# A change to a kernel

A Trainium2 kernel in Tile for eight cores. Each change is traced through the code before it is run; then its result is given, and at the end why.

## The inputs

From the reference program:

~~~python
D_MODEL = 1024
BATCH = 1
SEQ = 128
DEPTH = 1
DEC_BATCH = 1
DEC_SEQ = 512
PAST_LEN = 128
GRID_W = 64
FFT_GROUPS = 4
FFT_GC = 128
FFT_W = FFT_GROUPS * FFT_GC
SGU_GROUPS = 4
SGU_GC = 128
SGU_W = SGU_GROUPS * SGU_GC
SGU_CHUNK = 128
GLA_H = 4
GLA_DK = 128
GLA_DV = 256
GLA_LR = 16
GLA_GATE_NORM = 16.0
GLA_CHUNK = 64
D_FF = 2816
N_BRANCH = 3
N_ADA = 6
LN_EPS = 1e-5
SPLITS = [FFT_W, SGU_W, SGU_W, GLA_H * GLA_DK, GLA_H * GLA_DK, GLA_H * GLA_DV, GLA_H * GLA_DV, 2 * GLA_LR, N_BRANCH * D_MODEL]
D_IN = sum(SPLITS)
kernel_name = "hybrid_fourier_sgu_gla_diffusion_step"
_first_inputs = setup_float32
_narrow_inputs = setup_float32
~~~

The reference program's inputs, by name, type and shape, before any split over the cores:

~~~text
x_prompt: bfloat16 [1, 128, 1024]
x_sample: bfloat16 [1, 512, 1024]
state_gla: bfloat16 [1, 1, 2, 4, 128, 256]
c: bfloat16 [1, 1024]
c_ctx: bfloat16 [1024]
w_in: bfloat16 [1, 1024, 7712]
b_merge: bfloat16 [1, 3, 1024]
w_fft_out: bfloat16 [1, 512, 1024]
sgu_g: bfloat16 [1, 512]
sgu_ws: bfloat16 [1, 4, 128, 128]
sgu_b: bfloat16 [1, 4, 128]
w_sgu_out: bfloat16 [1, 512, 1024]
gla_w2: bfloat16 [1, 2, 16, 512]
gla_b: bfloat16 [1, 2, 512]
gla_norm_g: bfloat16 [1, 256]
w_gla_out: bfloat16 [1, 1024, 1024]
w_o: bfloat16 [1, 1024, 1024]
ln1_g: bfloat16 [1, 1024]
ln1_b: bfloat16 [1, 1024]
w_ada: bfloat16 [1, 1024, 6144]
b_ada: bfloat16 [1, 6144]
w_up: bfloat16 [1, 1024, 5632]
w_dw: bfloat16 [1, 3, 3, 2816]
b_dw: bfloat16 [1, 2816]
w_down: bfloat16 [1, 2816, 1024]
ln2_g: bfloat16 [1, 1024]
ln2_b: bfloat16 [1, 1024]
~~~

## The kernel

This version passes the check below. Parts that the changes do not touch are left out, as marked.

~~~python
import numpy as np
import concourse.bass as bass
from concourse import mybir
from concourse.libnrt import PhysicalAddress, get_dma_mask_from_physical, logical_to_physical_core_id
ALL = ("core_a", "core_b", "hbm")
PAIR = ("core_a", "core_b")
G8 = [list(range(8))]
BF = mybir.dt.bfloat16
F32 = mybir.dt.float32
A = mybir.AluOpType
ACT = mybir.ActivationFunctionType
EPS = 1e-5
ALPHA = 2.0 ** 0.25
I32 = mybir.dt.int32
def input_shard_spec():
    return {
        "sgu_ws": (None, PAIR, None, None),
        "sgu_b": (None, PAIR, None),
        "sgu_g": (None, ALL),
        "gla_w2": (None, None, None, PAIR),
        "gla_b": (None, None, PAIR),
        "gla_norm_g": (None, "hbm"),
        "state_gla": (None, None, None, PAIR, None, "hbm"),
        "b_merge": (None, None, ALL),
        "w_dw": (None, None, None, ALL),
        "b_dw": (None, ALL),
        "w_down": (None, ALL, None),
    }
# ... lines 29 to 34 left out
    cc = np.zeros((128, 8, 128), np.float32)
# ... lines 36 to 40 left out
    cc[0, 5] = 1.0
# ... lines 42 to 67 left out
def kernel(tc, ins, outs):
# ... lines 69 to 71 left out
    class Ordered:
        def __init__(self, eng):
            self.eng = eng
        def __getattr__(self, name):
            f = getattr(self.eng, name)
            def call(*a, **k):
                return tc.keep_in_program_order(f(*a, **k))
            return call
    v_, s_, g_, t_ = [Ordered(e) for e in (nc.vector, nc.scalar, nc.gpsimd, nc.tensor)]
    cc_np, cs_np, dft_np, dfp_np, rsel_np, oh_np = _consts(b16)
    cc_d = nc.inline_tensor(cc_np.astype(b16), name="c_misc")
# ... lines 83 to 86 left out
    oh_d = nc.inline_tensor(oh_np.astype(b16), name="c_oh")
    xp = ins["x_prompt"]
    xs = ins["x_sample"]
    w_in = ins["w_in"]
    w_ada = ins["w_ada"]
    with tc.sbuf_pool(name="sb", bufs=1) as sb, tc.psum_pool(name="ps", bufs=1) as ps:
        share = dict(
            xt="R10a", rsv="R10a", xn="R10b", ocr="R10b", yr="R10b", hT="R10c", part="R10c",
            dft="R8a", dg="R8a", afr="R5c", h2r0="R5c", ubr="R5d", h2r1="R5d",
            eP0="E0", gel0="E0", eP1="E1", gel1="E1", eN0="E2", gel2="E2", eN1="E3", act0="E3", qT="E4", act1="E4", kT="E5", act2="E5", sm0="sm0", tr="E8", nrm="nrm", ors="E8", rc="E9", mT="E9", fT="E6", afs="E6", o2="E7", ubs="E7",
            w_g0="R2h", w_os0="R2h", w_g1="R2i", w_os1="R2i", w_r="R2j", gb10="R2j", w_f="R2k", gb11="R2k",
            ada1="R4a", ap_="R4a",
            W0="R5a", x1="R5a", W1="R5b", tt="R5b",
            w_q="R2a", xn2="R2a", w_k="R2b", yo="R2b", m1="R2c", rg="R2d", m2="R2d",
            sp="R2e", m3="R2e", junk="R2f", xlo="R2f", S0="R2g", xhi="R2g",
        )
        def T(shape, dt, name):
            return sb.tile(shape, dt, name=name, tag=share.get(name, name))
        def big(name):
            return ps.tile([128, 1024], F32, tag="big", bufs=2, name=name)
        def sm(name, dt=F32):
            return ps.tile([128, 512] if dt == F32 else [128, 1024], dt, tag="sm", bufs=4, name=name)
        pid = nc.sync.partition_id()
        pid_a = nc.scalar.partition_id()
        pair = pid // 2
        half = pid % 2
        def act(out, in_, func, **k):
            return s_.activation(out, in_, func, **k)
        flight = []
        def nosync(r, prev):
            tc.add_manual_dep(r.ins, prev.ins.name, mybir.DependencyInfo(mybir.DependencyClass.NoSync, mybir.DependencyReason.DATA), reason="order")
            return r
        def ld(dst, src, after=None, limit=3.0):
            r = nc.sync.dma_start(out=dst, in_=src)
            n = dst.dtype_size() if hasattr(dst, "dtype_size") else 2
            row = dst.shape[-1] * n
            tot = n
            for e in dst.shape:
                tot *= e
            est = tot / (330.0 if row >= 512 else 180.0) / 1000.0
            dep, ahead = None, 0.0
            for prev, e in reversed(flight):
                if ahead >= limit:
                    dep = prev
                    break
                ahead += e
            for d in (dep, after):
                if d is not None:
                    tc.add_manual_dep(
                        r.ins, d.ins.name,
                        mybir.DependencyInfo(mybir.DependencyClass.Sync, mybir.DependencyReason.DATA), reason="load order")
            flight.append((r, est))
            return r
        def wcols(dst, w, col, n, k0=0, k1=8, **k):
            ld(dst, w[0, 128 * k0:128 * k1, bass.ds(col, n)].rearrange("(k p) c -> p k c", p=128), **k)
        crow = T([16, 128], BF, "crow")
        brow = T([6, 128], BF, "brow")
        xt = T([128, 5, 1024], BF, "xt")
        cst = T([128, 8, 128], BF, "cst")
        ident = cst[:, 0, :]
        ada1 = T([128, 8, 256], BF, "ada1")
        def xload(eng, i):
            eng.dma_start(out=xt[:, i, :], in_=xs[0, 128 * i:128 * i + 128, :] if i < 4 else xp[0, :, :])
        nc.scalar.dma_start(out=crow[0:8, :], in_=ins["c"][0, :].rearrange("(k p) -> k p", p=128))
        nc.scalar.dma_start(out=crow[8:16, :], in_=ins["c_ctx"][:].rearrange("(k p) -> k p", p=128))
        nc.scalar.dma_start(out=cst[:], in_=cc_d[:, :, :])
        xload(nc.sync, 0)
        nc.sync.dma_start(out=ada1[:], in_=w_ada[0, :, bass.ds(pid * 256, 256)].rearrange("(k p) c -> p k c", p=128))
        nc.scalar.dma_start(out=brow[0:2, :], in_=ins["b_ada"][0, bass.ds(pid_a * 256, 256)].rearrange("(q p) -> q p", p=128))
        nc.scalar.dma_start(out=brow[2:6, :], in_=ins["b_ada"][0, bass.ds(pid_a * 512 + 2048, 512)].rearrange("(q p) -> q p", p=128))
        xload(nc.scalar, 1)
        xload(nc.sync, 2)
        xload(nc.scalar, 3)
        xload(nc.sync, 4)
        vrow = T([4, 128], BF, "vrow")
        nc.gpsimd.dma_start(out=vrow[0:3, :], in_=ins["b_merge"][0, :, :])
        nc.gpsimd.dma_start(out=vrow[3:4, :], in_=ins["gla_norm_g"][:, :])
        w_ulr = T([128, 8, 96], BF, "w_ulr")
        ld(w_ulr[:, :, 64:96], w_in[0, :, 4608:4640].rearrange("(k p) c -> p k c", p=128))
        wcols(w_ulr[:, :, 0:64], w_in, pid * 64 + 512, 64)
        w2t = T([128, 256], BF, "w2t")
        g_.memset(w2t[64:128, :], 0.0)
        nc.gpsimd.dma_start(out=w2t[64:80, 0:128], in_=ins["gla_w2"][0, 0, :, :])
        nc.gpsimd.dma_start(out=w2t[80:96, 128:256], in_=ins["gla_w2"][0, 1, :, :])
        nc.gpsimd.dma_start(out=w2t[96:97, :], in_=ins["gla_b"][0, :, :].rearrange("(o d) k -> o (d k)", o=1))
        w_k = T([128, 8, 128], BF, "w_k")
        wcols(w_k[:], w_in, pair * 128 + 2048, 128)
        w_vv = T([128, 8, 192], BF, "w_vv")
        wcols(w_vv[:, :, 64:192], w_in, pid * 128 + 2560, 128)
        wcols(w_vv[:, :, 0:64], w_in, pid * 64 + 1024, 64)
        w_q = T([128, 8, 128], BF, "w_q")
        wcols(w_q[:], w_in, pair * 128 + 1536, 128)
        s0 = T([128, 2, 128], BF, "s0")
        ld(s0[:], ins["state_gla"][0, 0, :, 0, :, :].rearrange("d k v -> k d v"))
        w_r = T([128, 8, 128], BF, "w_r")
        wcols(w_r[:], w_in, pid * 128 + 3584, 128)
# ... lines 183 to 209 left out
        w_o = T([128, 1024], BF, "w_o")
        ld(w_o[:], ins["w_o"][0, bass.ds(pid * 128, 128), :])
        w_fo = T([128, 4, 128], BF, "w_fo")
        w_so = T([128, 4, 128], BF, "w_so")
        w_go = T([128, 8, 128], BF, "w_go")
        for nm, t, j in (("w_sgu_out", w_so, 4), ("w_fft_out", w_fo, 4), ("w_gla_out", w_go, 8)):
            ld(t[:], ins[nm][0, :, bass.ds(pid * 128, 128)].rearrange("(p j) c -> p j c", j=j))
        xo = T([80, 1024], BF, "xo")
        ld(xo[0:64, :], xs[0, :, :].rearrange("(i s j) d -> s i j d", i=4, s=8)[bass.ds(pid, 1)].rearrange("o i j d -> (o i) j d"))
        ld(xo[64:80, :], xp[0, bass.ds(pid * 16, 16), :])
        rsel = T([128, 5, 80], BF, "rsel")
        ld(rsel[:], rsel_d[:, :, :])
        CT = (128, 128, 96)
        one_t = T([128, 1], BF, "one_t")
        v_.memset(one_t[:], 1.0)
        eps_t = T([128, 1], F32, "eps_t")
        v_.memset(eps_t[:], EPS)
        mhalf = T([128, 20], F32, "mhalf")
        v_.memset(mhalf[:], -0.5)
        def rsqrt_act(dst, var):
            act(dst, var, ACT.Abs_reciprocal_sqrt, bias=eps_t[0:var.shape[0], :])
        def rsqrt_pool(dst, src, pre=1.0):
            v_.tensor_scalar(dst, src, pre, EPS, A.mult, A.add)
            g_.tensor_tensor(dst, dst, mhalf[:, 0:dst.shape[1]], A.pow)
        def wide(name, use_big=False):
            if use_big:
                return [(big(name), 0, 640)]
            return [(sm(name + "a"), 0, 512), (sm(name + "b"), 512, 640)]
        def part_of(p, a, b):
            for t, c0, c1 in p:
                if c0 <= a and b <= c1:
                    return t[:, a - c0:b - c0]
            raise AssertionError
        def each(p, f):
            for t, c0, c1 in p:
                f(t[:, 0:c1 - c0], slice(c0, c1))
        def send(col, d, s, sem, **kw):
            inc = col.remote_dma_broadcast_einops(d, s, remote_sem=sem, **kw)
            tc.keep_in_program_order(col.last_trigger)
            return inc
        def exchange(pairs, stream=None, **kw):
            with tc.collective(replica_groups=G8, shared_outs=[d for d, _ in pairs], sems=len(pairs), stream=stream) as col:
                for (d, s), sem in zip(pairs, col.sems):
                    inc = send(col, d, s, sem, **kw)
                    col.wait_inc(sem, inc, acquire=[d])
        ce = T([16, 128], F32, "ce")
        act(ce[:], crow[:], ACT.Tanh, scale=0.5)
        warm = T([128, 1], F32, "warm")
        act(warm[:], eps_t[:], ACT.Abs_reciprocal_sqrt)
        csl = T([16, 128], BF, "csl")
        v_.tensor_scalar(ce[:], ce[:], 0.5, 0.5, A.mult, A.add)
        v_.tensor_mul(csl[:], ce[:], crow[:])
        pt = sm("pt", BF)
        t_.transpose(pt[:, 0:16], csl[:], ident[0:16, 0:16])
        condT = T([128, 16], BF, "condT")
        v_.tensor_copy(condT[:], pt[:, 0:16])
        t_.transpose(pt[:, 16:22], brow[:], ident[0:6, 0:6])
        bT = T([128, 6], F32, "bT")
        cview = condT[:].rearrange("p (c k) -> p k c", c=2)
        def mods_mm(adat, nq, name):
            pm = sm("pm_" + name)
            pmv = pm[:, 0:2 * nq].rearrange("p (q c) -> p q c", c=2)
            for q in range(nq):
                for k in range(8):
                    t_.matmul(pmv[:, q, :], lhsT=adat[:, k, 128 * q:128 * q + 128], rhs=cview[:, k, :], start=(k == 0), stop=(k == 7))
            return pmv
        def mods_add(pmv, nq, boff, name):
            mo = T([128, nq, 2], F32, "mo_" + name)
            v_.tensor_tensor(mo[:], pmv, bT[:, boff:boff + nq].unsqueeze(2).to_broadcast([128, nq, 2]), A.add)
            return mo
        hT = T([128, 8, 640], BF, "hT")
        xn = T([128, 5, 1024], BF, "xn")
        st0 = T([128, 5, 2, 6], F32, "st0")
        mv0 = T([128, 5, 2], F32, "mv0")
        rs0 = T([128, 5], F32, "rs0")
        sm0 = T([128, 2], F32, "sm0")
        junk = T([128, 1024], BF, "junk")
        def stat0(i):
            for h in range(2):
                v_.bn_stats(st0[:, i, h, :], xt[:, i, 512 * h:512 * h + 512])
            v_.bn_aggr(mv0[:, i, :], st0[:, i].rearrange("p a b -> p (a b)"))
        pm1 = mods_mm(ada1, 2, "1")
        pv = sm("pv", BF)
        t_.transpose(pv[:, 0:4], vrow[:], ident[0:4, 0:4])
        vecT = T([128, 4], F32, "vecT")
        stat0(0)
        act(junk[:], xt[:, 1, :], ACT.Square, accum_out=sm0[:, 1:2], scale=1.0 / 32)
        act(junk[:], xt[:, 1, :], ACT.Copy, accum_out=sm0[:, 0:1], scale=1.0 / 1024)
        v_.tensor_copy(bT[:], pt[:, 16:22])
        mo1 = mods_add(pm1, 2, 0, "1")
        v_.tensor_scalar_mul(vecT[:], pv[:, 0:4], 0.5)
        rm1 = T([128, 16, 2], F32, "rm1")
        exchange([(rm1[:], mo1[:])], repeat="R p q c -> S p (R q) c")
        nb0 = T([128, 2], F32, "nb0")
        def neg(i):
            v_.scalar_tensor_tensor(nb0[:, i:i + 1], mv0[:, i, 0:1], -1.0, rs0[:, i:i + 1], A.mult, A.mult)
        def norm_act(i):
            act(xn[:, i, :], xt[:, i, :], ACT.Identity, scale=rs0[:, i:i + 1], bias=nb0[:, i:i + 1])
        def norm_dve(i):
            v_.tensor_scalar(xn[:, i, :], xt[:, i, :], mv0[:, i, 0:1], rs0[:, i:i + 1], A.subtract, A.mult)
        rsqrt_act(rs0[:, 0:1], mv0[:, 0, 1:2])
        stat0(2)
        v_.tensor_copy(mv0[:, 1, 0:1], sm0[:, 0:1])
        v_.tensor_tensor(mv0[:, 1, 1:2], sm0[:, 0:1], sm0[:, 0:1], A.mult)
        neg(0)
        v_.tensor_tensor(mv0[:, 1, 1:2], sm0[:, 1:2], mv0[:, 1, 1:2], A.subtract)
        rsqrt_act(rs0[:, 1:2], mv0[:, 1, 1:2])
        norm_act(0)
        stat0(3)
        rsqrt_act(rs0[:, 2:3], mv0[:, 2, 1:2])
        neg(1)
        norm_act(1)
        stat0(4)
        norm_dve(2)
        rsqrt_act(rs0[:, 3:4], mv0[:, 3, 1:2])
        rsqrt_act(rs0[:, 4:5], mv0[:, 4, 1:2])
        norm_dve(3)
        norm_dve(4)
        sc1 = T([128, 8, 2], F32, "sc1")
        v_.tensor_scalar_add(sc1[:], rm1[:, 8:16, :], 1.0)
        def pmm(p, w, n, k0, k1):
            for k in range(k0, k1):
                for a, b in ((0, 512), (512, 640)):
                    t_.matmul(part_of(p, a, b)[0:n, :], lhsT=w[:, k, :], rhs=hT[:, k, a:b], start=(k == 0), stop=(k == 7))
        def proj(name, w, n=128, use_big=False):
            p = wide(name, use_big)
            pmm(p, w, n, 0, 8)
            return p
        def busy(n):
            pw_ = sm("pw_")
            for _ in range(n):
                t_.matmul(pw_[:, 0:512], lhsT=ident, rhs=cst[:, 0:4, :].rearrange("p a b -> p (a b)"), start=True, stop=True)
        busy(12)
        p_u = wide("p_u", True)
        p_k = wide("p_k", True)
        for k in range(10):
            if k < 8:
                ph = sm("ph", BF)
                for i in range(5):
                    t_.transpose(ph[:, 128 * i:128 * i + 128], xn[:, i, 128 * k:128 * k + 128], ident)
                v_.tensor_scalar(hT[:, k, 0:512], ph[:, 0:512], sc1[:, k, 0:1], rm1[:, k, 0:1], A.mult, A.add)
                act(hT[:, k, 512:640], ph[:, 512:640], ACT.Identity, scale=sc1[:, k, 1:2], bias=rm1[:, k, 1:2])
            if k >= 2:
                pmm(p_u, w_ulr, 96, k - 2, k - 1)
                pmm(p_k, w_k, 128, k - 2, k - 1)
        p_u, p_k = p_u[0][0], p_k[0][0]
        ul = T([128, 640], BF, "ul")
        g_.memset(ul[96:97, :], 1.0)
        v_.tensor_copy(ul[0:96, :], p_u[0:96, 0:640])
        kT = T([128, 640], BF, "kT")
        v_.tensor_copy(kT[:], p_k[:, 0:640])
        vvg = T([128, 5, 192], BF, "vvg")
        vv = vvg[:, :, 64:192]
        def vproj(b):
            p_v = sm("p_v%d" % b)
            n = 2 if b < 2 else 1
            for i in range(2 * b, 2 * b + n):
                for k in range(8):
                    t_.matmul(p_v[:, 192 * (i % 2):192 * (i % 2) + 192], lhsT=hT[:, k, 128 * i:128 * i + 128], rhs=w_vv[:, k, :], start=(k == 0), stop=(k == 7))
            v_.tensor_copy(vvg[:, 2 * b:2 * b + n, :], p_v[:, 0:192 * n].rearrange("p (t f) -> p t f", f=192))
# ... lines 370 to 374 left out
        for ct in range(3):
            t_.transpose(pw[0:CT[ct], 128 + 16 * ct:128 + 16 * ct + 10], wdr[:, 128 * ct:128 * ct + CT[ct]], ident[0:10, 0:10])
        act(wsT[:], pw[:, 0:128], ACT.Copy)
        for ct in range(3):
            act(wdT[0:CT[ct], ct, :], pw[0:CT[ct], 128 + 16 * ct:128 + 16 * ct + 10], ACT.Copy)
        sp = T([128, 5, 256], BF, "sp")
# ... lines 381 to 417 left out
        S = [T([128, 10, 128], BF, "S%d" % d) for d in range(2)]
        W = [T([128, 10, 128], F32, "W%d" % d) for d in range(2)]
# ... lines 420 to 434 left out
        def state(d, c, pc):
            if d == 0:
                act(S[d][:, c, :], W[d][:, pc, :], ACT.Copy, scale=dec[d][:, pc:pc + 1])
            else:
                g_.tensor_scalar(S[d][:, c, :], W[d][:, pc, :], dec[d][:, pc:pc + 1], 0.0, A.mult, A.add)
        def scan(n):
            for d in range(2):
                c = n if d == 0 else 7 - n
                o = 512 * (c % 2) + 128 * (c // 2)
                u = pU[d][:, o:o + 128]
                if n == 0:
                    v_.tensor_tensor(W[d][:, c, :], u, s0[:, d, :], A.add)
                else:
                    pc = c - 1 if d == 0 else c + 1
                    state(d, c, pc)
                    v_.scalar_tensor_tensor(W[d][:, c, :], W[d][:, pc, :], dec[d][:, pc:pc + 1], u, A.mult, A.add)
# ... lines 451 to 462 left out
        def intra(d):
            pA = wide("pA%d" % d)
            for i in range(5):
                sl = slice(128 * i, 128 * i + 128)
                t_.matmul(part_of(pA, 128 * i, 128 * i + 128), lhsT=kg[d][:, sl], rhs=qg[d][:, sl], start=True, stop=True)
            return pA
        def mask(d, pA):
            a_ = T([128, 640], BF, "am%d" % d)
            each(pA, lambda p, sl: v_.tensor_tensor(
                a_[:, sl].rearrange("p (i c) -> p i c", c=128), p.rearrange("p (i c) -> p i c", c=128),
                cst[:, 3 + d, :].unsqueeze(1).to_broadcast([128, (sl.stop - sl.start) // 128, 128]), A.mult))
            am.append(a_)
# ... lines 475 to 502 left out
        ocs = T([128, 640], BF, "ocs")
        CUT = ((0, 384), (384, 640))
        for c0, c1 in CUT:
# ... lines 506 to 508 left out
        ocr = T([128, 8, 640], BF, "ocr")
# ... lines 510 to 520 left out
        for ct in range(3):
# ... lines 522 to 540 left out
        def gate(n):
            p_g = proj("p_g%d" % n, w_g[n])
            t = T([128, 640], BF, "tg%d" % n)
            each(p_g, lambda p, sl: act(t[:, sl], p, ACT.Tanh, scale=0.5, bias=vecT[:, n:n + 1]))
            tg.append(t)
# ... lines 546 to 596 left out
        def rowgate_t(n, off, mul):
            gc = T([128, 2, 8], BF, "gc%d" % n)
            v_.tensor_copy(gc[:], rm2[:, off:off + 8, :].rearrange("p k c -> p c k"))
            pg = sm("pgT", BF)
            t_.transpose(pg[0:16, 0:128], gc[:].rearrange("p c k -> p (c k)"), ident)
            gr = T([16, 128], BF, "gr%d" % n)
            v_.tensor_scalar_mul(gr[:], pg[0:16, 0:128], mul)
            return gr
        def rowgate(n, c, gr):
            pb = big("pb%d%d" % (n, c))
            for k in range(8):
                t_.matmul(pb[:, 128 * k:128 * k + 128], lhsT=oh[:, 8 * c + k, :], rhs=gr[:], start=True, stop=True)
            gbt = T([128, 1024], BF, "gb%d%d" % (n, c))
            act(gbt[:], pb[:, :], ACT.Copy)
            return gbt
        def yout(name, w, src, nk, cuts, use_big=False):
            p = wide(name, use_big)
            for a, b in cuts:
                for j in range(nk):
                    t_.matmul(part_of(p, a, b), lhsT=w[:, j, :], rhs=src[:, j, a:b], start=(j == 0), stop=(j == nk - 1))
            return p
        m1 = T([128, 640], F32, "m1")
        m2 = T([128, 640], F32, "m2")
        m3 = T([128, 640], F32, "m3")
        mT = T([128, 640], BF, "mT")
# ... lines 622 to 636 left out
        def rescale(n):
            c0, c1 = CUT[n]
            for eng, m0, m1_ in ((g_, 6, 8), (v_, 0, 6)):
                o = ocr[:, m0:m1_, c0:c1]
                eng.tensor_tensor(o, o, ors[:, c0:c1].unsqueeze(1).to_broadcast([128, m1_ - m0, c1 - c0]), A.mult)
        rescale(0)
        each(yb, lambda p, sl: v_.scalar_tensor_tensor(m2[:, sl], tg[1][:, sl], 1.0, p, A.add, A.mult))
        rescale(1)
        v_.tensor_tensor(m1[:], m1[:], m2[:], A.add)
        yc = wide("yc", True)[0][0]
        for a, b in ((0, 384), (384, 512), (512, 640)):
            for j in range(8):
                t_.matmul(yc[:, a:b], lhsT=w_go[:, j, :], rhs=ocr[:, j, a:b], start=(j == 0), stop=(j == 7))
        w_os = [T([128, 1024], BF, "w_os%d" % c) for c in range(2)]
        for c in range(2):
            v_.tensor_mul(w_os[c][:], w_o[:], gb1[c][:])
        for n, (c0, c1) in enumerate(CUT):
            v_.scalar_tensor_tensor(m3[:, c0:c1], tg[2][:, c0:c1], 1.0, yc[:, c0:c1], A.add, A.mult)
            v_.tensor_tensor(mT[:, c0:c1], m3[:, c0:c1], m1[:, c0:c1], A.add)
        def rscatter(nm, stream, p, partial, middle):
            part = T([128, 5, 1024], BF, "part")
            rsv = T([128, 5, 1024], BF, "rsv")
            with tc.collective(replica_groups=G8, shared_outs=[rsv[:]], sems=5, stream=stream) as col:
                for i in range(5):
                    if i % 3 < 2 or nm == "p_y":
                        pd = big("pd_%s%d" % (nm, i))
                        pd = [pd[:, 0:512], pd[:, 512:1024]]
                    else:
                        pd = [sm("pd_%s%d%d" % (nm, i, h))[:] for h in range(2)]
                    partial(pd, i)
                    v_.tensor_copy(part[:, i, 0:512], pd[0])
                    act(part[:, i, 512:1024], pd[1], ACT.Copy)
                    inc = send(col, rsv[:, i, :], part[:, i, :], col.sems[i], rearrange="R (S j) n -> S (R j) n", sizes=dict(j=16))
                    col.wait_inc(col.sems[i], inc, acquire=[rsv[:, i, :]])
            middle()
            for i in range(5):
                for h in range(2):
                    t_.matmul(p[h][0:80, :], lhsT=rsel[:, i, :], rhs=rsv[:, i, 512 * h:512 * h + 512], start=False, stop=(i == 4))
            return [t[0:80, :] for t in p]
        def base1(p):
            for h in range(2):
                sl = slice(512 * h, 512 * h + 512)
                t_.matmul(p[h][0:80, :], lhsT=cst[0:80, 6, 0:80], rhs=xo[:, sl], start=True, stop=False)
                t_.matmul(p[h][0:80, :], lhsT=cst[0:80, 7, 0:80], rhs=xo[:, sl], start=False, stop=False)
        def partial1(p, i):
            for h in range(2):
                t_.matmul(p[h], lhsT=mT[:, 128 * i:128 * i + 128], rhs=w_os[i // 4][:, 512 * h:512 * h + 512], start=True, stop=True)
        p_x = [sm("p_x0"), sm("p_x1")]
        base1(p_x)
        sc2 = T([128, 8, 2], F32, "sc2")
        def middle1():
            v_.tensor_scalar_add(sc2[:], rm2[:, 16:24, :], 1.0)
            busy(6)
        p_x = rscatter("p_x", "r", p_x, partial1, middle1)
        dg = T([128, 27, 128], BF, "dg")
        for ct in range(3):
            n = CT[ct]
            for tp in range(9):
                g_.tensor_scalar(dg[0:n, 9 * ct + tp, 0:n], ident[0:n, 0:n], wdT[0:n, ct, tp:tp + 1], 0.0, A.mult, A.add)
        def lnorm(t, name):
            st = T([80, 2, 6], F32, "st_" + name)
            mv = T([80, 2], F32, "mv_" + name)
            rs = T([80, 1], F32, "rs_" + name)
            for h in range(2):
                v_.bn_stats(st[:, h, :], t[h])
            v_.bn_aggr(mv[:], st[:].rearrange("p a b -> p (a b)"))
            rsqrt_act(rs[:], mv[:, 1:2])
            return mv, rs
        def affine(p, gname, bname, name, out):
            mv, rs = lnorm(p, name)
            tt = T([80, 1024], F32, "tt")
            for h in range(2):
                sl = slice(512 * h, 512 * h + 512)
                v_.scalar_tensor_tensor(tt[:, sl], p[h], mv[:, 0:1], lnv[gname][:, sl], A.subtract, A.mult)
                v_.scalar_tensor_tensor(out[:, sl], tt[:, sl], rs[:], lnv[bname][:, sl], A.mult, A.add)
        x1 = T([80, 1024], F32, "x1")
        affine(p_x, "ln1_g", "ln1_b", "a", x1)
        mv2, rs2 = lnorm([x1[:, 0:512], x1[:, 512:1024]], "b")
        nb2 = T([80, 1], F32, "nb2")
        v_.scalar_tensor_tensor(nb2[:], mv2[:, 0:1], -1.0, rs2[:], A.mult, A.mult)
        xn2 = T([80, 1024], BF, "xn2")
        xn2_act = act(xn2[:, 512:1024], x1[:, 512:1024], ACT.Identity, scale=rs2[:], bias=nb2[:])
        xn2_dve = v_.tensor_scalar(xn2[:, 0:512], x1[:, 0:512], mv2[:, 0:1], rs2[:], A.subtract, A.mult)
        h2 = [T([128, 4, 80], BF, "h2%d" % h) for h in range(2)]
        h2r = [T([128, 8, 4, 80], BF, "h2r%d" % h) for h in range(2)]
        with tc.collective(replica_groups=G8, shared_outs=[h2r[0][:], h2r[1][:]], sems=2) as col:
            for h in range(2):
# ... lines 724 to 736 left out
                inc = send(col, h2r[h][:], h2[h][:], col.sems[h], repeat="R p k f -> S p R k f")
                col.wait_inc(col.sems[h], inc, acquire=[h2r[h][:]])
        def up(name, w, ct):
            p = big(name)
            n = CT[ct]
            for k in range(8):
                lt = w[:, k, 128 * ct:128 * ct + n]
                r = h2r[k // 4][:, :, k % 4, :].rearrange("p r (i j) -> p i r j", i=5)
                t_.matmul(p[0:n, 0:512], lhsT=lt, rhs=r[:, 0:4], start=(k == 0), stop=(k == 7))
                t_.matmul(p[0:n, 512:640], lhsT=lt, rhs=r[:, 4], start=(k == 0), stop=(k == 7))
            return p
        for d in range(2):
            nc.sync.dma_start(
                out=outs[2][0, 0, d, :, :, :].rearrange("h k v -> k h v"),
                in_=fir[:, d, :, :].rearrange("p (h s) v -> p h (s v)", s=2))
# ... lines 752 to 755 left out
        xhi = T([80, 1024], BF, "xhi")
        xlo = T([80, 1024], BF, "xlo")
# ... lines 758 to 761 left out
        def base2(p):
            for h in range(2):
                sl = slice(512 * h, 512 * h + 512)
                t_.matmul(p[h][0:80, :], lhsT=ident[0:80, 0:80], rhs=xhi[:, sl], start=True, stop=False)
                t_.matmul(p[h][0:80, :], lhsT=ident[0:80, 0:80], rhs=xlo[:, sl], start=False, stop=False)
        p_y = [sm("p_y0"), sm("p_y1")]
        base2(p_y)
        w_ds = [w_dn, T([128, 3, 1024], BF, "w_ds1")]
        actv = []
        yr = T([128, 5, 1024], BF, "yr")
        for i in range(5):
            g_.memset(yr[:, i, :], 0.0)
        for ct in range(3):
# ... lines 775 to 785 left out
            if ct < 2:
                c = 1 - ct
                for q in range(3):
                    v_.tensor_mul(w_ds[c][0:CT[q], q, :], w_dn[0:CT[q], q, :], gb2[c][0:CT[q], :])
            gel = T([128, 640], BF, "gel%d" % ct)
            actv.append(T([128, 640], BF, "act%d" % ct))
            each(p_c, lambda p, sl: act(gel[0:n, sl], p[0:n, :], ACT.Gelu_apprx_tanh, bias=wdT[0:n, ct, 9:10]))
            v_.tensor_tensor(actv[ct][0:n, :], gel[0:n, :], p_g2[0:n, 0:640], A.mult)
        def partial2(p, i):
            for ct in range(3):
                n = CT[ct]
                for h in range(2):
                    sl = slice(512 * h, 512 * h + 512)
                    t_.matmul(p[h], lhsT=actv[ct][0:n, 128 * i:128 * i + 128], rhs=w_ds[i // 4][0:n, ct, sl], start=(ct == 0), stop=(ct == 2))
        act(warm[:], eps_t[:], ACT.Abs_reciprocal_sqrt)
        p_y = rscatter("p_y", "r", p_y, partial2, lambda: None)
        yo = T([80, 1024], BF, "yo")
        mv, rs = lnorm(p_y, "c")
        nb = T([80, 1], F32, "nb_c")
        nrm = T([80, 512], BF, "nrm")
        tt = T([80, 1024], F32, "tt")
        v_.scalar_tensor_tensor(tt[:, 0:512], p_y[0], mv[:, 0:1], lnv["ln2_g"][:, 0:512], A.subtract, A.mult)
        v_.scalar_tensor_tensor(nb[:], mv[:, 0:1], -1.0, rs[:], A.mult, A.mult)
        act(nrm[:], p_y[1], ACT.Identity, scale=rs[:], bias=nb[:])
        v_.scalar_tensor_tensor(yo[:, 0:512], tt[:, 0:512], rs[:], lnv["ln2_b"][:, 0:512], A.mult, A.add)
        for eng, c0, c1 in ((g_, 384, 512), (v_, 0, 384)):
            eng.tensor_tensor(nrm[:, c0:c1], nrm[:, c0:c1], lnv["ln2_g"][:, 512 + c0:512 + c1], A.mult)
            eng.tensor_tensor(yo[:, 512 + c0:512 + c1], nrm[:, c0:c1], lnv["ln2_b"][:, 512 + c0:512 + c1], A.add)
        with tc.collective(replica_groups=G8, shared_outs=[yr[:]], sems=5) as col:
            for arm in tc.SwitchCoreId([mybir.EngineType.Pool], n=128):
                r = arm.logical % 8
                first = logical_to_physical_core_id(arm.logical - r, arm.node_id_4)
                pa = PhysicalAddress.from_phys(first, node_id=arm.node_id_4)
                mask_of = [
                    get_dma_mask_from_physical(logical_to_physical_core_id(arm.logical - r + q, arm.node_id_4), first) for q in range(8)]
                for i in range(5):
                    col.remote_dma(
                        yr[16 * r:16 * r + 16, i, :], yo[16 * i:16 * i + 16, :], remote_sem=col.sems[i],
                        pid=pa.pnc, routing_id=pa.rid, dma_engine_mask=mask_of[r])
                if r == 0:
                    for i in range(5):
                        col.wait_inc(col.sems[i], sum(bin(m).count("1") for m in mask_of), acquire=[yr[:, i, :]])
        for i in range(5):
            dst = outs[1][0, 128 * i:128 * i + 128, :] if i < 4 else outs[0][0, :, :]
            (nc.scalar if i % 2 else nc.sync).dma_start(out=dst, in_=yr[:, i, :])
~~~

## The check

Each version is built for the chip and then run in the instruction-level simulator with its race detector on. The run must end, and the outputs must be finite and agree with the reference within bounds. A version can fail by a data race, a semaphore race, a deadlock, NaN or inf, wrong values, a read of memory that it has not written, or a refusal by the build. The simulator fills memory that was never written with NaN and refuses most reads of bytes that still belong to an earlier tile. Tile gives a tile its slot at its first write; tiles of one tag take their slots in the order in which the code first writes them, while other ready work may be reordered; a deadlock over slots is found when the kernel is built.

## Change 1, to the kernel above

~~~diff
--- before.py
+++ after.py
@@ -14,6 +14,8 @@
 I32 = mybir.dt.int32
 def input_shard_spec():
     return {
+        "x_prompt": (None, ALL, None),
+        "x_sample": (None, ALL, None),
         "sgu_ws": (None, PAIR, None, None),
         "sgu_b": (None, PAIR, None),
         "sgu_g": (None, ALL),
@@ -91,14 +93,14 @@
     w_ada = ins["w_ada"]
     with tc.sbuf_pool(name="sb", bufs=1) as sb, tc.psum_pool(name="ps", bufs=1) as ps:
         share = dict(
-            xt="R10a", rsv="R10a", xn="R10b", ocr="R10b", yr="R10b", hT="R10c", part="R10c",
+            xnr="R10b", xT0="ocs", xn0="R2f", ocr="R10b", yr="R10b", hT="R10c", part="R10c",
             dft="R8a", dg="R8a", afr="R5c", h2r0="R5c", ubr="R5d", h2r1="R5d",
             eP0="E0", gel0="E0", eP1="E1", gel1="E1", eN0="E2", gel2="E2", eN1="E3", act0="E3", qT="E4", act1="E4", kT="E5", act2="E5", sm0="sm0", tr="E8", nrm="nrm", ors="E8", rc="E9", mT="E9", fT="E6", afs="E6", o2="E7", ubs="E7",
             w_g0="R2h", w_os0="R2h", w_g1="R2i", w_os1="R2i", w_r="R2j", gb10="R2j", w_f="R2k", gb11="R2k",
             ada1="R4a", ap_="R4a",
             W0="R5a", x1="R5a", W1="R5b", tt="R5b",
             w_q="R2a", xn2="R2a", w_k="R2b", yo="R2b", m1="R2c", rg="R2d", m2="R2d",
-            sp="R2e", m3="R2e", junk="R2f", xlo="R2f", S0="R2g", xhi="R2g",
+            sp="R2e", m3="R2e", xlo="R2f", S0="R2g", xhi="R2g",
         )
         def T(shape, dt, name):
             return sb.tile(shape, dt, name=name, tag=share.get(name, name))
@@ -106,10 +108,6 @@
             return ps.tile([128, 1024], F32, tag="big", bufs=2, name=name)
         def sm(name, dt=F32):
             return ps.tile([128, 512] if dt == F32 else [128, 1024], dt, tag="sm", bufs=4, name=name)
-        pid = nc.sync.partition_id()
-        pid_a = nc.scalar.partition_id()
-        pair = pid // 2
-        half = pid % 2
         def act(out, in_, func, **k):
             return s_.activation(out, in_, func, **k)
         flight = []
@@ -141,23 +139,23 @@
             ld(dst, w[0, 128 * k0:128 * k1, bass.ds(col, n)].rearrange("(k p) c -> p k c", p=128), **k)
         crow = T([16, 128], BF, "crow")
         brow = T([6, 128], BF, "brow")
-        xt = T([128, 5, 1024], BF, "xt")
         cst = T([128, 8, 128], BF, "cst")
         ident = cst[:, 0, :]
         ada1 = T([128, 8, 256], BF, "ada1")
-        def xload(eng, i):
-            eng.dma_start(out=xt[:, i, :], in_=xs[0, 128 * i:128 * i + 128, :] if i < 4 else xp[0, :, :])
+        xo = T([80, 1024], BF, "xo")
         nc.scalar.dma_start(out=crow[0:8, :], in_=ins["c"][0, :].rearrange("(k p) -> k p", p=128))
         nc.scalar.dma_start(out=crow[8:16, :], in_=ins["c_ctx"][:].rearrange("(k p) -> k p", p=128))
-        nc.scalar.dma_start(out=cst[:], in_=cc_d[:, :, :])
-        xload(nc.sync, 0)
-        nc.sync.dma_start(out=ada1[:], in_=w_ada[0, :, bass.ds(pid * 256, 256)].rearrange("(k p) c -> p k c", p=128))
+        nc.scalar.dma_start(out=cst[:, 0, :], in_=cc_d[:, 0, :])
+        nc.sync.dma_start(out=xo[0:64, :], in_=xs[0, :, :])
+        nc.sync.dma_start(out=xo[64:80, :], in_=xp[0, :, :])
+        pid = nc.sync.partition_id()
+        pid_a = nc.scalar.partition_id()
+        pair = pid // 2
+        half = pid % 2
+        ld(ada1[:], w_ada[0, :, bass.ds(pid * 256, 256)].rearrange("(k p) c -> p k c", p=128))
         nc.scalar.dma_start(out=brow[0:2, :], in_=ins["b_ada"][0, bass.ds(pid_a * 256, 256)].rearrange("(q p) -> q p", p=128))
         nc.scalar.dma_start(out=brow[2:6, :], in_=ins["b_ada"][0, bass.ds(pid_a * 512 + 2048, 512)].rearrange("(q p) -> q p", p=128))
-        xload(nc.scalar, 1)
-        xload(nc.sync, 2)
-        xload(nc.scalar, 3)
-        xload(nc.sync, 4)
+        nc.scalar.dma_start(out=cst[:, 1:8, :], in_=cc_d[:, 1:8, :])
         vrow = T([4, 128], BF, "vrow")
         nc.gpsimd.dma_start(out=vrow[0:3, :], in_=ins["b_merge"][0, :, :])
         nc.gpsimd.dma_start(out=vrow[3:4, :], in_=ins["gla_norm_g"][:, :])
@@ -171,8 +169,99 @@
         nc.gpsimd.dma_start(out=w2t[96:97, :], in_=ins["gla_b"][0, :, :].rearrange("(o d) k -> o (d k)", o=1))
         w_k = T([128, 8, 128], BF, "w_k")
         wcols(w_k[:], w_in, pair * 128 + 2048, 128)
+        CT = (128, 128, 96)
+        one_t = T([128, 1], BF, "one_t")
+        v_.memset(one_t[:], 1.0)
+        eps_t = T([128, 1], F32, "eps_t")
+        v_.memset(eps_t[:], EPS)
+        mhalf = T([128, 20], F32, "mhalf")
+        v_.memset(mhalf[:], -0.5)
+        def rsqrt_act(dst, var):
+            act(dst, var, ACT.Abs_reciprocal_sqrt, bias=eps_t[0:var.shape[0], :])
+        def rsqrt_pool(dst, src, pre=1.0):
+            v_.tensor_scalar(dst, src, pre, EPS, A.mult, A.add)
+            g_.tensor_tensor(dst, dst, mhalf[:, 0:dst.shape[1]], A.pow)
+        def wide(name, use_big=False):
+            if use_big:
+                return [(big(name), 0, 640)]
+            return [(sm(name + "a"), 0, 512), (sm(name + "b"), 512, 640)]
+        def part_of(p, a, b):
+            for t, c0, c1 in p:
+                if c0 <= a and b <= c1:
+                    return t[:, a - c0:b - c0]
+            raise AssertionError
+        def each(p, f):
+            for t, c0, c1 in p:
+                f(t[:, 0:c1 - c0], slice(c0, c1))
+        def send(col, d, s, sem, **kw):
+            inc = col.remote_dma_broadcast_einops(d, s, remote_sem=sem, **kw)
+            tc.keep_in_program_order(col.last_trigger)
+            return inc
+        def exchange(pairs, stream=None, **kw):
+            with tc.collective(replica_groups=G8, shared_outs=[d for d, _ in pairs], sems=len(pairs), stream=stream) as col:
+                for (d, s), sem in zip(pairs, col.sems):
+                    inc = send(col, d, s, sem, **kw)
+                    col.wait_inc(sem, inc, acquire=[d])
+        def lnorm(t, name, rsqrt):
+            st = T([80, 2, 6], F32, "st_" + name)
+            mv = T([80, 2], F32, "mv_" + name)
+            rs = T([80, 1], F32, "rs_" + name)
+            for h in range(2):
+                v_.bn_stats(st[:, h, :], t[h])
+            v_.bn_aggr(mv[:], st[:].rearrange("p a b -> p (a b)"))
+            rsqrt(rs[:], mv[:, 1:2])
+            return mv, rs
+        warm = T([128, 1], F32, "warm")
+        act(warm[:], eps_t[:], ACT.Tanh)
+        mv0, rs0 = lnorm([xo[:, 0:512], xo[:, 512:1024]], "0", lambda d, var: g_.tensor_scalar(d, var, EPS, -0.5, A.add, A.pow))
+        ce = T([16, 128], F32, "ce")
+        act(ce[:], crow[:], ACT.Tanh, scale=0.5)
+        csl = T([16, 128], BF, "csl")
+        v_.tensor_scalar(ce[:], ce[:], 0.5, 0.5, A.mult, A.add)
+        v_.tensor_mul(csl[:], ce[:], crow[:])
+        pt = sm("pt", BF)
+        t_.transpose(pt[:, 0:16], csl[:], ident[0:16, 0:16])
+        condT = T([128, 16], BF, "condT")
+        v_.tensor_copy(condT[:], pt[:, 0:16])
+        bT = T([128, 6], F32, "bT")
+        cview = condT[:].rearrange("p (c k) -> p k c", c=2)
+        def mods_mm(adat, nq, name):
+            pm = sm("pm_" + name)
+            pmv = pm[:, 0:2 * nq].rearrange("p (q c) -> p q c", c=2)
+            for q in range(nq):
+                for k in range(8):
+                    t_.matmul(pmv[:, q, :], lhsT=adat[:, k, 128 * q:128 * q + 128], rhs=cview[:, k, :], start=(k == 0), stop=(k == 7))
+            return pmv
+        def mods_add(pmv, nq, boff, name):
+            mo = T([128, nq, 2], F32, "mo_" + name)
+            v_.tensor_tensor(mo[:], pmv, bT[:, boff:boff + nq].unsqueeze(2).to_broadcast([128, nq, 2]), A.add)
+            return mo
+        xn0 = T([80, 1024], BF, "xn0")
+        for h in range(2):
+            sl = slice(512 * h, 512 * h + 512)
+            v_.tensor_scalar(xn0[:, sl], xo[:, sl], mv0[:, 0:1], rs0[:], A.subtract, A.mult)
+        xT0 = T([128, 2, 4, 80], BF, "xT0")
+        xnr = T([128, 2, 8, 4, 80], BF, "xnr")
+        pt0 = []
+        for h in range(2):
+            pt0.append(sm("pt0", BF))
+            for k in range(4):
+                t_.transpose(pt0[h][:, 80 * k:80 * k + 80], xn0[:, 512 * h + 128 * k:512 * h + 128 * k + 128], ident[0:80, 0:80])
+        pm1 = mods_mm(ada1, 2, "1")
+        t_.transpose(pt[:, 16:22], brow[:], ident[0:6, 0:6])
+        pv = sm("pv", BF)
+        t_.transpose(pv[:, 0:4], vrow[:], ident[0:4, 0:4])
+        vecT = T([128, 4], F32, "vecT")
+        v_.tensor_copy(xT0[:, 0], pt0[0][:, 0:320].rearrange("p (k t) -> p k t", k=4))
+        x_sent = act(xT0[:, 1], pt0[1][:, 0:320].rearrange("p (k t) -> p k t", k=4), ACT.Copy)
+        exchange([(xnr[:, h], xT0[:, h]) for h in range(2)], "o", repeat="R p k f -> S p R k f")
+        v_.tensor_copy(bT[:], pt[:, 16:22])
+        mo1 = mods_add(pm1, 2, 0, "1")
+        v_.tensor_scalar_mul(vecT[:], pv[:, 0:4], 0.5)
+        rm1 = T([128, 16, 2], F32, "rm1")
+        exchange([(rm1[:], mo1[:])], repeat="R p q c -> S p (R q) c")
         w_vv = T([128, 8, 192], BF, "w_vv")
-        wcols(w_vv[:, :, 64:192], w_in, pid * 128 + 2560, 128)
+        wcols(w_vv[:, :, 64:192], w_in, pid * 128 + 2560, 128, after=x_sent)
         wcols(w_vv[:, :, 0:64], w_in, pid * 64 + 1024, 64)
         w_q = T([128, 8, 128], BF, "w_q")
         wcols(w_q[:], w_in, pair * 128 + 1536, 128)
@@ -214,117 +303,9 @@
         w_go = T([128, 8, 128], BF, "w_go")
         for nm, t, j in (("w_sgu_out", w_so, 4), ("w_fft_out", w_fo, 4), ("w_gla_out", w_go, 8)):
             ld(t[:], ins[nm][0, :, bass.ds(pid * 128, 128)].rearrange("(p j) c -> p j c", j=j))
-        xo = T([80, 1024], BF, "xo")
-        ld(xo[0:64, :], xs[0, :, :].rearrange("(i s j) d -> s i j d", i=4, s=8)[bass.ds(pid, 1)].rearrange("o i j d -> (o i) j d"))
-        ld(xo[64:80, :], xp[0, bass.ds(pid * 16, 16), :])
         rsel = T([128, 5, 80], BF, "rsel")
         ld(rsel[:], rsel_d[:, :, :])
-        CT = (128, 128, 96)
-        one_t = T([128, 1], BF, "one_t")
-        v_.memset(one_t[:], 1.0)
-        eps_t = T([128, 1], F32, "eps_t")
-        v_.memset(eps_t[:], EPS)
-        mhalf = T([128, 20], F32, "mhalf")
-        v_.memset(mhalf[:], -0.5)
-        def rsqrt_act(dst, var):
-            act(dst, var, ACT.Abs_reciprocal_sqrt, bias=eps_t[0:var.shape[0], :])
-        def rsqrt_pool(dst, src, pre=1.0):
-            v_.tensor_scalar(dst, src, pre, EPS, A.mult, A.add)
-            g_.tensor_tensor(dst, dst, mhalf[:, 0:dst.shape[1]], A.pow)
-        def wide(name, use_big=False):
-            if use_big:
-                return [(big(name), 0, 640)]
-            return [(sm(name + "a"), 0, 512), (sm(name + "b"), 512, 640)]
-        def part_of(p, a, b):
-            for t, c0, c1 in p:
-                if c0 <= a and b <= c1:
-                    return t[:, a - c0:b - c0]
-            raise AssertionError
-        def each(p, f):
-            for t, c0, c1 in p:
-                f(t[:, 0:c1 - c0], slice(c0, c1))
-        def send(col, d, s, sem, **kw):
-            inc = col.remote_dma_broadcast_einops(d, s, remote_sem=sem, **kw)
-            tc.keep_in_program_order(col.last_trigger)
-            return inc
-        def exchange(pairs, stream=None, **kw):
-            with tc.collective(replica_groups=G8, shared_outs=[d for d, _ in pairs], sems=len(pairs), stream=stream) as col:
-                for (d, s), sem in zip(pairs, col.sems):
-                    inc = send(col, d, s, sem, **kw)
-                    col.wait_inc(sem, inc, acquire=[d])
-        ce = T([16, 128], F32, "ce")
-        act(ce[:], crow[:], ACT.Tanh, scale=0.5)
-        warm = T([128, 1], F32, "warm")
-        act(warm[:], eps_t[:], ACT.Abs_reciprocal_sqrt)
-        csl = T([16, 128], BF, "csl")
-        v_.tensor_scalar(ce[:], ce[:], 0.5, 0.5, A.mult, A.add)
-        v_.tensor_mul(csl[:], ce[:], crow[:])
-        pt = sm("pt", BF)
-        t_.transpose(pt[:, 0:16], csl[:], ident[0:16, 0:16])
-        condT = T([128, 16], BF, "condT")
-        v_.tensor_copy(condT[:], pt[:, 0:16])
-        t_.transpose(pt[:, 16:22], brow[:], ident[0:6, 0:6])
-        bT = T([128, 6], F32, "bT")
-        cview = condT[:].rearrange("p (c k) -> p k c", c=2)
-        def mods_mm(adat, nq, name):
-            pm = sm("pm_" + name)
-            pmv = pm[:, 0:2 * nq].rearrange("p (q c) -> p q c", c=2)
-            for q in range(nq):
-                for k in range(8):
-                    t_.matmul(pmv[:, q, :], lhsT=adat[:, k, 128 * q:128 * q + 128], rhs=cview[:, k, :], start=(k == 0), stop=(k == 7))
-            return pmv
-        def mods_add(pmv, nq, boff, name):
-            mo = T([128, nq, 2], F32, "mo_" + name)
-            v_.tensor_tensor(mo[:], pmv, bT[:, boff:boff + nq].unsqueeze(2).to_broadcast([128, nq, 2]), A.add)
-            return mo
         hT = T([128, 8, 640], BF, "hT")
-        xn = T([128, 5, 1024], BF, "xn")
-        st0 = T([128, 5, 2, 6], F32, "st0")
-        mv0 = T([128, 5, 2], F32, "mv0")
-        rs0 = T([128, 5], F32, "rs0")
-        sm0 = T([128, 2], F32, "sm0")
-        junk = T([128, 1024], BF, "junk")
-        def stat0(i):
-            for h in range(2):
-                v_.bn_stats(st0[:, i, h, :], xt[:, i, 512 * h:512 * h + 512])
-            v_.bn_aggr(mv0[:, i, :], st0[:, i].rearrange("p a b -> p (a b)"))
-        pm1 = mods_mm(ada1, 2, "1")
-        pv = sm("pv", BF)
-        t_.transpose(pv[:, 0:4], vrow[:], ident[0:4, 0:4])
-        vecT = T([128, 4], F32, "vecT")
-        stat0(0)
-        act(junk[:], xt[:, 1, :], ACT.Square, accum_out=sm0[:, 1:2], scale=1.0 / 32)
-        act(junk[:], xt[:, 1, :], ACT.Copy, accum_out=sm0[:, 0:1], scale=1.0 / 1024)
-        v_.tensor_copy(bT[:], pt[:, 16:22])
-        mo1 = mods_add(pm1, 2, 0, "1")
-        v_.tensor_scalar_mul(vecT[:], pv[:, 0:4], 0.5)
-        rm1 = T([128, 16, 2], F32, "rm1")
-        exchange([(rm1[:], mo1[:])], repeat="R p q c -> S p (R q) c")
-        nb0 = T([128, 2], F32, "nb0")
-        def neg(i):
-            v_.scalar_tensor_tensor(nb0[:, i:i + 1], mv0[:, i, 0:1], -1.0, rs0[:, i:i + 1], A.mult, A.mult)
-        def norm_act(i):
-            act(xn[:, i, :], xt[:, i, :], ACT.Identity, scale=rs0[:, i:i + 1], bias=nb0[:, i:i + 1])
-        def norm_dve(i):
-            v_.tensor_scalar(xn[:, i, :], xt[:, i, :], mv0[:, i, 0:1], rs0[:, i:i + 1], A.subtract, A.mult)
-        rsqrt_act(rs0[:, 0:1], mv0[:, 0, 1:2])
-        stat0(2)
-        v_.tensor_copy(mv0[:, 1, 0:1], sm0[:, 0:1])
-        v_.tensor_tensor(mv0[:, 1, 1:2], sm0[:, 0:1], sm0[:, 0:1], A.mult)
-        neg(0)
-        v_.tensor_tensor(mv0[:, 1, 1:2], sm0[:, 1:2], mv0[:, 1, 1:2], A.subtract)
-        rsqrt_act(rs0[:, 1:2], mv0[:, 1, 1:2])
-        norm_act(0)
-        stat0(3)
-        rsqrt_act(rs0[:, 2:3], mv0[:, 2, 1:2])
-        neg(1)
-        norm_act(1)
-        stat0(4)
-        norm_dve(2)
-        rsqrt_act(rs0[:, 3:4], mv0[:, 3, 1:2])
-        rsqrt_act(rs0[:, 4:5], mv0[:, 4, 1:2])
-        norm_dve(3)
-        norm_dve(4)
         sc1 = T([128, 8, 2], F32, "sc1")
         v_.tensor_scalar_add(sc1[:], rm1[:, 8:16, :], 1.0)
         def pmm(p, w, n, k0, k1):
@@ -339,19 +320,19 @@
             pw_ = sm("pw_")
             for _ in range(n):
                 t_.matmul(pw_[:, 0:512], lhsT=ident, rhs=cst[:, 0:4, :].rearrange("p a b -> p (a b)"), start=True, stop=True)
-        busy(12)
+        busy(9)
         p_u = wide("p_u", True)
         p_k = wide("p_k", True)
-        for k in range(10):
-            if k < 8:
-                ph = sm("ph", BF)
-                for i in range(5):
-                    t_.transpose(ph[:, 128 * i:128 * i + 128], xn[:, i, 128 * k:128 * k + 128], ident)
-                v_.tensor_scalar(hT[:, k, 0:512], ph[:, 0:512], sc1[:, k, 0:1], rm1[:, k, 0:1], A.mult, A.add)
-                act(hT[:, k, 512:640], ph[:, 512:640], ACT.Identity, scale=sc1[:, k, 1:2], bias=rm1[:, k, 1:2])
-            if k >= 2:
-                pmm(p_u, w_ulr, 96, k - 2, k - 1)
-                pmm(p_k, w_k, 128, k - 2, k - 1)
+        for k in range(8):
+            for f0, n, t0 in ((0, 64, 0), (512, 16, 64)):
+                d = hT[:, k, f0:f0 + 8 * n].rearrange("p (r t) -> p r t", r=8)
+                x = xnr[:, k // 4, :, k % 4, t0:t0 + n]
+                if f0 == 0:
+                    v_.tensor_scalar(d, x, sc1[:, k, 0:1], rm1[:, k, 0:1], A.mult, A.add)
+                else:
+                    act(d, x, ACT.Identity, scale=sc1[:, k, 1:2], bias=rm1[:, k, 1:2])
+            pmm(p_u, w_ulr, 96, k, k + 1)
+            pmm(p_k, w_k, 128, k, k + 1)
         p_u, p_k = p_u[0][0], p_k[0][0]
         ul = T([128, 640], BF, "ul")
         g_.memset(ul[96:97, :], 1.0)
@@ -678,9 +659,11 @@
                 sl = slice(512 * h, 512 * h + 512)
                 t_.matmul(p[h][0:80, :], lhsT=cst[0:80, 6, 0:80], rhs=xo[:, sl], start=True, stop=False)
                 t_.matmul(p[h][0:80, :], lhsT=cst[0:80, 7, 0:80], rhs=xo[:, sl], start=False, stop=False)
+        def owners(t, i):
+            return t[:, 0:512].rearrange("p (s i j) -> p i s j", s=8, i=4)[:, i] if i < 4 else t[:, 512:640]
         def partial1(p, i):
             for h in range(2):
-                t_.matmul(p[h], lhsT=mT[:, 128 * i:128 * i + 128], rhs=w_os[i // 4][:, 512 * h:512 * h + 512], start=True, stop=True)
+                t_.matmul(p[h], lhsT=owners(mT, i), rhs=w_os[i // 4][:, 512 * h:512 * h + 512], start=True, stop=True)
         p_x = [sm("p_x0"), sm("p_x1")]
         base1(p_x)
         sc2 = T([128, 8, 2], F32, "sc2")
@@ -693,17 +676,8 @@
             n = CT[ct]
             for tp in range(9):
                 g_.tensor_scalar(dg[0:n, 9 * ct + tp, 0:n], ident[0:n, 0:n], wdT[0:n, ct, tp:tp + 1], 0.0, A.mult, A.add)
-        def lnorm(t, name):
-            st = T([80, 2, 6], F32, "st_" + name)
-            mv = T([80, 2], F32, "mv_" + name)
-            rs = T([80, 1], F32, "rs_" + name)
-            for h in range(2):
-                v_.bn_stats(st[:, h, :], t[h])
-            v_.bn_aggr(mv[:], st[:].rearrange("p a b -> p (a b)"))
-            rsqrt_act(rs[:], mv[:, 1:2])
-            return mv, rs
         def affine(p, gname, bname, name, out):
-            mv, rs = lnorm(p, name)
+            mv, rs = lnorm(p, name, rsqrt_act)
             tt = T([80, 1024], F32, "tt")
             for h in range(2):
                 sl = slice(512 * h, 512 * h + 512)
@@ -711,7 +685,7 @@
                 v_.scalar_tensor_tensor(out[:, sl], tt[:, sl], rs[:], lnv[bname][:, sl], A.mult, A.add)
         x1 = T([80, 1024], F32, "x1")
         affine(p_x, "ln1_g", "ln1_b", "a", x1)
-        mv2, rs2 = lnorm([x1[:, 0:512], x1[:, 512:1024]], "b")
+        mv2, rs2 = lnorm([x1[:, 0:512], x1[:, 512:1024]], "b", rsqrt_act)
         nb2 = T([80, 1], F32, "nb2")
         v_.scalar_tensor_tensor(nb2[:], mv2[:, 0:1], -1.0, rs2[:], A.mult, A.mult)
         xn2 = T([80, 1024], BF, "xn2")
@@ -741,9 +715,9 @@
             n = CT[ct]
             for k in range(8):
                 lt = w[:, k, 128 * ct:128 * ct + n]
-                r = h2r[k // 4][:, :, k % 4, :].rearrange("p r (i j) -> p i r j", i=5)
-                t_.matmul(p[0:n, 0:512], lhsT=lt, rhs=r[:, 0:4], start=(k == 0), stop=(k == 7))
-                t_.matmul(p[0:n, 512:640], lhsT=lt, rhs=r[:, 4], start=(k == 0), stop=(k == 7))
+                r = h2r[k // 4][:, :, k % 4, :]
+                t_.matmul(p[0:n, 0:512], lhsT=lt, rhs=r[:, :, 0:64], start=(k == 0), stop=(k == 7))
+                t_.matmul(p[0:n, 512:640], lhsT=lt, rhs=r[:, :, 64:80], start=(k == 0), stop=(k == 7))
             return p
         for d in range(2):
             nc.sync.dma_start(
@@ -796,11 +770,11 @@
                 n = CT[ct]
                 for h in range(2):
                     sl = slice(512 * h, 512 * h + 512)
-                    t_.matmul(p[h], lhsT=actv[ct][0:n, 128 * i:128 * i + 128], rhs=w_ds[i // 4][0:n, ct, sl], start=(ct == 0), stop=(ct == 2))
+                    t_.matmul(p[h], lhsT=owners(actv[ct][0:n, :], i), rhs=w_ds[i // 4][0:n, ct, sl], start=(ct == 0), stop=(ct == 2))
         act(warm[:], eps_t[:], ACT.Abs_reciprocal_sqrt)
         p_y = rscatter("p_y", "r", p_y, partial2, lambda: None)
         yo = T([80, 1024], BF, "yo")
-        mv, rs = lnorm(p_y, "c")
+        mv, rs = lnorm(p_y, "c", rsqrt_act)
         nb = T([80, 1], F32, "nb_c")
         nrm = T([80, 512], BF, "nrm")
         tt = T([80, 1024], F32, "tt")
@@ -818,13 +792,12 @@
                 pa = PhysicalAddress.from_phys(first, node_id=arm.node_id_4)
                 mask_of = [
                     get_dma_mask_from_physical(logical_to_physical_core_id(arm.logical - r + q, arm.node_id_4), first) for q in range(8)]
-                for i in range(5):
-                    col.remote_dma(
-                        yr[16 * r:16 * r + 16, i, :], yo[16 * i:16 * i + 16, :], remote_sem=col.sems[i],
-                        pid=pa.pnc, routing_id=pa.rid, dma_engine_mask=mask_of[r])
+                for i, d, sl in ((r // 2, yr[64 * (r % 2):64 * (r % 2) + 64, r // 2, :], slice(0, 64)), (4, yr[16 * r:16 * r + 16, 4, :], slice(64, 80))):
+                    col.remote_dma(d, yo[sl, :], remote_sem=col.sems[i], pid=pa.pnc, routing_id=pa.rid, dma_engine_mask=mask_of[r])
                 if r == 0:
                     for i in range(5):
-                        col.wait_inc(col.sems[i], sum(bin(m).count("1") for m in mask_of), acquire=[yr[:, i, :]])
+                        senders = mask_of[2 * i:2 * i + 2] if i < 4 else mask_of
+                        col.wait_inc(col.sems[i], sum(bin(m).count("1") for m in senders), acquire=[yr[:, i, :]])
         for i in range(5):
             dst = outs[1][0, 128 * i:128 * i + 128, :] if i < 4 else outs[0][0, :, :]
             (nc.scalar if i % 2 else nc.sync).dma_start(out=dst, in_=yr[:, i, :])
~~~

### Trace

1. Hunks in order.
 - Spec: `x_prompt` and `x_sample` become sharded over `ALL` on their token axis.
 - `share`: `xt`, `xn`, `junk` leave and `rsv` gets its own tag. `xnr` enters R10b, `xT0` enters tag `ocs`, `xn0` enters R2f.
 - `pid` reads move below the first loads.
 - `xo` is loaded early from the shard; `cst` is loaded in two pieces; `ada1` goes through `ld`.
 - Helpers move up, and `lnorm` takes an rsqrt function.
 - New front end: normalise 80 rows, transpose, exchange to `xnr`; `w_vv` load gets `after=x_sent`.
 - The old statistics block goes; the hT loop reads `xnr`.
 - `owners` reorders the stationary columns in both partials; `up` drops its permutation.
 - The last collective sends 64+16 rows per core with new wait counts.

2. Sharding. 512/8 = 64 and 128/8 = 16 rows, so `xs[0, :, :]` fills `xo[0:64]` and `xp[0, :, :]` fills `xo[64:80]`: shapes agree. Is shard index equal to pid? `state_gla` splits PAIR then hbm, matching `pair = pid // 2` and `pid % 2`, and `b_merge` and `w_down` already use ALL beside weights sliced by pid. So core r holds sample tokens 64r..64r+63 and prompt tokens 16r..16r+15. A use of `xs` or `xp` in the left-out lines cannot be seen.

3. Space and tags. `xnr` is 2·8·4·80·2 = 10240 bytes, as are `ocr` (8·640·2) and `yr` (5·1024·2). `xT0` is 1280 bytes, as `ocs` is (640·2). `xn0` is 2048, as `xlo` is. `rsv` keeps the 10240 bytes that R10a had, and `st0` and its kind leave. Growth is nil. Order in each tag: xnr, ocr, yr; xT0, ocs; xn0, xlo. Each earlier tile has its last reader (hT loop, send, transposes) well before the next first write.

4. Names. `CT`, `eps_t`, `lnorm`, `exchange` are defined before their first use. `mv0`, `rs0` are now lnorm results, [80,2] and [80,1]. `warm` is written by Tanh and again by the later act. `pid` is defined before `ada1`, `pid_a` before `brow`. `ident` is cst[:, 0], written by the first scalar DMA; cst 1:8 follows and is read by `busy` later.

5. Normalisation. bn_stats on 512-wide halves, bn_aggr, then `g_.tensor_scalar(d, var, EPS, -0.5, A.add, A.pow)`: (var+eps)^-0.5, SBUF only, so GpSimd may do it. The passing code already runs `A.pow` on this engine in `rsqrt_pool`, though as tensor_tensor; the Trainium skill does not say whether the scalar form is refused. xn0 is bf16, as xn was.

6. PSUM slots, four of `sm`. First writes: pt, pt0[0], pt0[1], pm_1, then pv as fifth. Could pv wait for ever? If it takes pt's slot, it needs the `bT` copy done. That copy needs the brow transpose, which PE issues before pv, and on VectorE follows the xT0 copy, which needs pt0[0], earlier on PE too. VectorE meets pv only at `vecT`, after `bT` and `mo1`. Taking pt0[0]'s slot needs only the xT0 copy. There is no cycle.

7. Transposes: input [80,128], identity [80,80], output [128,80] at column 80k; byte offset 160k is a multiple of 4 and the count is even. The Trainium skill's pairing rule for 2-byte transposes is met. Last, k=3, ends at 320 of 1024 columns. The copies read exactly 0:320.

8. Exchange. d = xnr[:, h] is [128,8,4,80], s = xT0[:, h] is [128,4,80], and "R p k f -> S p R k f" is the form the h2 exchange uses with the same shapes. Two sems, one per half, each acquired on its own half. Stream "o" beside the default stream: its other users, if any, are in left-out lines.

9. `after=x_sent`: the sync queue's w_vv load waits for the ScalarE copy. Does that copy need anything queued behind on sync? It needs pt0[1], hence xn0, xo and cst[:, 0], plus crow through PE order; xo is issued earlier on sync and the others on scalar. Nothing is behind it. `x_sent` must expose `.ins`, as `xn2_act` is kept from the same call.

10. hT. k=0: d = hT[:, 0, 0:512] as [128,8,64], x = xnr[:, 0, :, 0, 0:64]: column 64r+t is token 64r+t. Prompt: hT[:, 0, 512:640] as [128,8,16], column 512+16r+t. k=5: half 1, slot 1, matching features 512+128. k=7: half 1, slot 3. Natural token order, as before. pmm(k) follows its own hT rows, start at k=0, stop at 7.

11. Scatter. Old xo row 16i+j was token 128i+16s+j; new row 16i+j is token 64s+16i+j. `owners(mT, i)` takes columns s·64+i·16+j for fixed i, ordered s·16+j. The send gives core S rows 16S..16S+15, so core S gets 64S+16i+j for chunk i. i=0: 64S+j; i=3: 64S+48+j; i=4: 512+16S+j. With rsel placing chunk i at 16i+j (its constant is in `_consts`, left out, but unchanged), the sums meet xo's rows. Gate index i//4 still separates sample and prompt.

12. Is a stationary [128, 8, 16] with steps 64 and 1 legal? Partitions come from dim 0 and later dims are element steps, as the Trainium skill's SBUF page requires; M is 128. `owners(actv[ct][0:n, :], i)` is the same with n partitions. A builder check on the stationary's rank is not visible.

13. `up`: rhs r[:, :, 0:64] is [128,8,64], 512 columns in one bank; 64:80 gives 128. h2r column f is row f, so output column 64r+f is the token. The order that the convolution saw before is kept.

14. Last collective. r=0: yr[0:64, 0]; r=3: yr[64:128, 1]; r=7: yr[64:128, 3]; token 64r = 128(r//2)+64(r%2). Prompt goes to yr[16r.., 4]. Sem i<4 gets senders 2i and 2i+1, and the wait sums masks 2i:2i+2; sem 4 gets all eight. Before, each DMA counted its mask's bits, so counts agree: sem 3 gets masks 6 and 7. All rows of yr are covered: 2·64 and 8·16.

15. Removed code: the xt loads and old statistics went with every printed reader (xn, junk, nb0, sm0). `lnorm` calls all carry the third argument.

16. Weighing. Token order, buffer sizes, slot order and semaphore counts all close. Remaining risk sits in unseen builder rules: pow in GpSimd tensor_scalar, the two-dimensional stationary, stream "o". The riskiest new access is the `xnr` read in the hT loop, closed by `col.wait_inc(sem, inc, acquire=[d])` on each half. The forecast is a pass.

Verdict before the run: it passes the check (chance of passing: 82 in 100).

### Result

The version was refused by the build.

~~~text
AssertionError: tensor_scalar on nc.gpsimd: op0=add and op1=pow must each be one of bypass, add, subtract, mult, max, min, is_equal, is_gt, is_ge, is_le, is_lt, the Pool engine's TENSOR_SCALAR op set (neuron-cc: NCC_IXCG966 "Instruction engine check failed (Pool)"; a bit-vector op pair is a Vector-engine-only form there, NCC_IBIR766). not_equal and the bit-vector ops run on nc.vector.tensor_scalar; divide, pow, mod and abs_max on neither engine's tensor_scalar
~~~

## Why change 1 failed

Another version passed the same check. Against the failing version (the hunks that bear on the fault; 3 others are left out):

~~~diff
--- before.py
+++ after.py
@@ -180,7 +180,7 @@
             act(dst, var, ACT.Abs_reciprocal_sqrt, bias=eps_t[0:var.shape[0], :])
         def rsqrt_pool(dst, src, pre=1.0):
             v_.tensor_scalar(dst, src, pre, EPS, A.mult, A.add)
-            g_.tensor_tensor(dst, dst, mhalf[:, 0:dst.shape[1]], A.pow)
+            g_.tensor_tensor(dst, dst, mhalf[0:dst.shape[0], 0:dst.shape[1]], A.pow)
         def wide(name, use_big=False):
             if use_big:
                 return [(big(name), 0, 640)]
@@ -213,7 +213,7 @@
             return mv, rs
         warm = T([128, 1], F32, "warm")
         act(warm[:], eps_t[:], ACT.Tanh)
-        mv0, rs0 = lnorm([xo[:, 0:512], xo[:, 512:1024]], "0", lambda d, var: g_.tensor_scalar(d, var, EPS, -0.5, A.add, A.pow))
+        mv0, rs0 = lnorm([xo[:, 0:512], xo[:, 512:1024]], "0", rsqrt_pool)
         ce = T([16, 128], F32, "ce")
         act(ce[:], crow[:], ACT.Tanh, scale=0.5)
         csl = T([16, 128], BF, "csl")
~~~

The build stops at the first normalisation of the new front end. The version passes `lnorm` the function `lambda d, var: g_.tensor_scalar(d, var, EPS, -0.5, A.add, A.pow)`. When `lnorm` calls `rsqrt(rs[:], mv[:, 1:2])`, this becomes a `tensor_scalar` on `nc.gpsimd` with op0=add and op1=pow. By the message, that instruction on the Pool engine takes only bypass, add, subtract, mult, max, min and the listed comparisons, and pow is legal in neither engine's `tensor_scalar`. Operands, shapes and order play no part.

The passing version hands over `rsqrt_pool`: a VectorE `tensor_scalar` with mult and add, then `g_.tensor_tensor(dst, dst, mhalf[...], A.pow)`, so pow goes through a form that the build accepts. Because `var` here has 80 rows while `mhalf` has 128, that helper's operand is also cut to `mhalf[0:dst.shape[0], 0:dst.shape[1]]`. Replacing the lambda removes the refused instruction, and the cut only fits the helper to 80 rows; the value is still (var + EPS)^-0.5.

Three hunks of the passing version are not printed. The message says nothing of the strided stationary operand of step 12; whether the build would have refused it next is not shown.

On a chip. The build refuses this version, so no program exists and nothing reaches a chip.

The trace in hindsight. Step 5 went wrong. It quoted the deciding line, then leaned on "the passing code already runs `A.pow` on this engine in `rsqrt_pool`, though as tensor_tensor", and let "the Trainium skill does not say" stand as its answer on the point. Its "SBUF only, so GpSimd may do it" is the false sentence: being in SBUF is not enough. It assumed that an ALU op allowed in one instruction is allowed in another. Step 16 listed the point as a risk and still forecast a pass.

The printed code gave a warning: `rsqrt_pool` splits the work, with mult and add in `tensor_scalar` on VectorE and pow in `tensor_tensor` on GpSimd against a memset tile of -0.5. A whole tile kept for one exponent suggests that the scalar form was not available, and every other printed `g_.tensor_scalar` uses only mult and add.

Step 12 accepted the strided stationary from the partition rule alone; nothing printed shows whether the build takes it. Step 4 has a slip without bearing on the refusal: `cst[:, 0, :]` is written by the third DMA on the scalar queue, after the two `crow` loads, not by the first.

To carry over. When a change moves an ALU op into another instruction on the same engine, check that op against that instruction's own set: here pow is accepted in GpSimd's `tensor_tensor` but not in its `tensor_scalar`.
